# A change to a kernel

A Trainium2 kernel in Tile for eight cores. Each change is traced through the code before it is run; then its result is given, and at the end why.

## The inputs

From the reference program:

~~~python
D_MODEL = 1024
BATCH = 1
SEQ = 256
DEPTH = 2
N_MIXERS = 2
N_NSA_LAYERS = (DEPTH + 1) // 2
N_HG_LAYERS = DEPTH // 2
EPS = 1e-6
ROPE_THETA = 10000.0
NSA_HEADS = 16
NSA_KV_GROUPS = 4
NSA_HPG = NSA_HEADS // NSA_KV_GROUPS
NSA_HEAD_DIM = D_MODEL // NSA_HEADS
NSA_Q_W = NSA_HEADS * NSA_HEAD_DIM
NSA_KV_W = NSA_KV_GROUPS * NSA_HEAD_DIM
NSA_IN = 2 * NSA_Q_W + 6 * NSA_KV_W + 3 * NSA_HEADS
CMP_BLOCK = 32
CMP_STRIDE = 16
CMP_HIDDEN = 4 * NSA_HEAD_DIM
SEL_BLOCK = 64
SEL_TOPK = 16
WINDOW = 512
NSA_QBLOCK = 128
HG_EXPAND = 128
HG_HEADS = D_MODEL // HG_EXPAND
HG_KDIM = HG_EXPAND
HG_VDIM = D_MODEL // HG_HEADS
HG_K_W = HG_HEADS * HG_KDIM
HG_V_W = HG_HEADS * HG_VDIM
HG_IN = 2 * HG_K_W + 2 * HG_V_W
HG_CHUNK = 64
kernel_name = "nsa_hgrn2_interleaved_hybrid"
_drawn_inputs = setup_float32
def setup_float32(seed: int = 0) -> dict:
    key = jax.random.key(0)
    ks = jax.random.split(key, 16)
    nrm = lambda k, shape: jax.random.normal(k, shape, jnp.float32)
    w = lambda k, shape, fan_in: nrm(k, shape) * fan_in ** -0.5
    hd = NSA_HEAD_DIM
    return {
        "x": nrm(ks[0], (BATCH, SEQ, D_MODEL)),
        "norm_w": 1.0 + 0.01 * nrm(ks[1], (DEPTH, D_MODEL)),
        "nsa_w_in": w(ks[2], (N_NSA_LAYERS, D_MODEL, NSA_IN), D_MODEL),
        "nsa_pe_k": 0.02 * nrm(ks[3], (N_NSA_LAYERS, CMP_BLOCK, hd)),
        "nsa_pe_v": 0.02 * nrm(ks[4], (N_NSA_LAYERS, CMP_BLOCK, hd)),
        "nsa_wk1": w(ks[5], (N_NSA_LAYERS, CMP_BLOCK * hd, CMP_HIDDEN), CMP_BLOCK * hd),
        "nsa_wk2": w(ks[6], (N_NSA_LAYERS, CMP_HIDDEN, hd), CMP_HIDDEN),
        "nsa_wv1": w(ks[7], (N_NSA_LAYERS, CMP_BLOCK * hd, CMP_HIDDEN), CMP_BLOCK * hd),
        "nsa_wv2": w(ks[8], (N_NSA_LAYERS, CMP_HIDDEN, hd), CMP_HIDDEN),
        "nsa_w_out": w(ks[9], (N_NSA_LAYERS, NSA_Q_W, D_MODEL), NSA_Q_W),
        "hg_w_in": w(ks[10], (N_HG_LAYERS, D_MODEL, HG_IN), D_MODEL),
        "hg_lb_logits": 0.5 * nrm(ks[11], (DEPTH, HG_K_W)),
        "hg_norm": 1.0 + 0.01 * nrm(ks[12], (N_HG_LAYERS, HG_V_W)),
        "hg_w_out": w(ks[13], (N_HG_LAYERS, HG_V_W, D_MODEL), HG_V_W),
        "final_norm": 1.0 + 0.01 * nrm(ks[14], (D_MODEL,)),
    }
def setup_float32(seed=0):
    import zlib
    import numpy as np
    out = dict(_drawn_inputs(seed))
    spreads = {}
    factors = {'norm_w': 6.819,
     'nsa_pe_k': 8.0,
     'nsa_pe_v': 32.893,
     'hg_norm': 60.462,
     'final_norm': 33.144}
    for name, (base, spread) in spreads.items():
        noise = np.random.default_rng([zlib.crc32(name.encode()), seed]).standard_normal(out[name].shape)
        drawn = base * np.exp(spread * noise) if base else spread * noise
        out[name] = __import__('jax').numpy.asarray(drawn.astype(out[name].dtype))
    for name, factor in factors.items():
        out[name] = (out[name] * factor).astype(out[name].dtype)
    return out
def setup_inputs():
    return {k: jnp.asarray(v).astype(jnp.bfloat16) for k, v in setup_float32(0).items()}
~~~

## The kernel

This version passes the check below. Parts that the changes do not touch are left out, as marked.

~~~python
import numpy as np
import ml_dtypes
import concourse.bass as bass
from concourse import mybir
AF = mybir.ActivationFunctionType
ALU = mybir.AluOpType
AX = mybir.AxisListType
BF = mybir.dt.bfloat16
F32 = mybir.dt.float32
ET = mybir.EngineType
G8 = [list(range(8))]
NEG = -1.0e30
DBG = None
def input_shard_spec():
    return {}
def _consts():
    p = np.arange(128)
    c = {}
# ... lines 19 to 25 stand in the diff
    cos = np.concatenate([np.cos(ang), np.cos(ang)], 1)
    sin = np.concatenate([-np.sin(ang), np.sin(ang)], 1)
    rt = np.zeros((128, 2, 2, 64))
    for tau in range(2):
        rt[:, tau, 0] = cos[128 * tau : 128 * tau + 128]
        rt[:, tau, 1] = sin[128 * tau : 128 * tau + 128]
    n = np.arange(16)
# ... lines 33 to 43 stand in the diff
            for b in range(16):
                tok = 16 * b + 2 * j + par
                sel[j, tok % 128, tok // 128, par * 16 + b] = 1.0
    c["S"] = sel.reshape(1024, 64).astype(ml_dtypes.bfloat16)
    sumsel = (p[:, None] % 16 == n[None, :]).astype(np.float32)
    vm = np.zeros((128, 2))
    for r in range(32):
        vm[r, r // 16] = 1.0
    M = np.zeros((2, 128, 8, 128))
    D = np.zeros((2, 128, 8, 128))
    for tau in range(2):
# ... lines 55 to 66 left out
    assert np.array_equal(M[0, :, 1:], M[1, :, 1:]) and np.array_equal(D[0, :, 1:], D[1, :, 1:])
    fm = np.zeros((128, 5, 32))
# ... lines 69 to 85 left out
def _body(tc, ins, outs):
    nc = tc.nc
    C = _consts()
    dA = nc.inline_tensor(C["A"], name="cst_a")
    dF = nc.inline_tensor(C["F"], name="cst_f")
    dS = nc.inline_tensor(C["S"], name="cst_s")
    dH = nc.inline_tensor(C["H"], name="cst_h")
    dB = nc.inline_tensor(C["B"], name="cst_b")
    NF = C["F"].shape[1]
    NH = C["H"].shape[1]
# ... lines 96 to 99 left out
    sy = nc.sync
# ... lines 101 to 104 left out
    pid = nc.sync.partition_id()
    grp = pid // 2
    def dbg(name, ap):
        if DBG is not None:
            DBG.append(name)
            d = nc.dram_tensor("dbg_" + name, list(ap.shape), ap.dtype, kind="ExternalOutput")
            nc.scalar.dma_start(out=d[tuple(slice(None) for _ in ap.shape)], in_=ap)
    with tc.sbuf_pool(name="sb", bufs=1) as sb, tc.tile_pool(name="ps", bufs=1, space=bass.MemoryType.PSUM) as ps:
        def T(name, shape, dt=BF):
            return sb.tile(list(shape), dt, name=name, tag=name)
        def P(bank, name, shape, dt=F32):
# ... lines 116 to 122 stand in the diff
        act.dma_start(out=xn[:, 1, :], in_=x[0, 128:256, :])
        vec = T("vec", [16, 128])
# ... lines 125 to 145 stand in the diff
        for i, nm_ in enumerate(("nsa_pe_k", "nsa_pe_v")):
            sy.dma_start(
                out=pev[2 * i : 2 * i + 2, :],
                in_=ins[nm_][0].rearrange("c d -> (c d)").rearrange("(a r) -> a r", a=2)[:, bass.ds(pid * 128, 128)],
            )
        wkc = T("wkc", [128, 8, 512])
        sy.dma_start(out=wkc[:, 0:4, :], in_=Wk[:, 0:4, 1024:1536])
        sy.dma_start(out=wkc[:, 4:8, :], in_=Wk[:, 4:8, 1024:1536])
        w1 = T("w1", [128, 2, 2, 256])
        for kv, nm_ in enumerate(("nsa_wk1", "nsa_wv1")):
            sy.dma_start(
# ... lines 157 to 165 stand in the diff
        for kv, nm_ in enumerate(("nsa_wk2", "nsa_wv2")):
            sy.dma_start(out=w2[:, kv, :, :], in_=ins[nm_][0].rearrange("(a p) f -> p a f", p=128))
        cB = T("cB", [128, 18])
        sy.dma_start(out=cB[:], in_=dB[:, :])
        sumsel = cB[:, 0:16]
        xs = T("xs", [128, 256])
        for j in range(4):
            sy.dma_start(out=xs[32 * j : 32 * j + 32, :], in_=x[0, bass.ds(pid * 32, 32), 256 * j : 256 * j + 256])
        lbl = T("lbl", [128, 2, 128])
        gnb = T("gnb", [128, 128])
# ... lines 176 to 182 stand in the diff
            bulk.append(sy.dma_start(out=wo[:, k : k + 2, :], in_=wov[:, k : k + 2, :]))
        whg = T("whg", [128, 4, 8, 128])
        WHv = WH[0].rearrange("(k p) c -> p k c", p=128)
        def load_whg(i, off):
            return sy.dma_start(out=whg[:, i, :, :], in_=WHv[:, :, bass.ds(pid * 128 + off, 128)])
# ... lines 188 to 190 left out
        ld_ch = sy.dma_start(out=cH[:], in_=dH[:, :])
# ... lines 192 to 197 left out
        sy.dma_start(out=gnb[:], in_=ins["hg_norm"][0:1, bass.ds(pid * 128, 128)].to_broadcast([128, 128]))
        for j in range(4):
            sy.dma_start(
                out=fnb[32 * j : 32 * j + 32, :],
                in_=ins["final_norm"][256 * j : 256 * j + 256].unsqueeze(0).to_broadcast([32, 256]),
# ... lines 203 to 206 left out
        for k in range(0, 8, 2):
            wh_loads.append(sy.dma_start(out=wh[:, k : k + 2, :], in_=whv[:, k : k + 2, :]))
        epsb = T("epsb", [128, 1], F32)
        pool.memset(epsb[:], 1e-6)
        zer = T("zer", [128, 512])
        dve.memset(zer[:], 0.0)
        identf = T("identf", [128, 128], F32)
        pool.tensor_copy(identf[:], ident)
# ... lines 215 to 221 stand in the diff
        Dx = T("Dx", [128, 8, 128])
        pool.memset(Dx[:], 0.0)
        pool.tensor_copy(Dx[:, 0, :], ident)
        for l in range(1, 8):
            m = 128 >> l
            pool.tensor_copy(
                Dx[:, l, :].rearrange("p (n two m) -> p n two m", two=2, m=m)[:, :, 0, :],
                ident.rearrange("p (n two m) -> p n two m", two=2, m=m)[:, :, 0, :],
            )
        wjunk = P("H", "wjunk", [128, 512])
        def warm(n, bank=None):
            for _ in range(n):
# ... lines 234 to 246 stand in the diff
        dve.tensor_copy(vT[:], vps[:])
        ss0 = T("ss0", [128, 2], F32)
# ... lines 249 to 270 stand in the diff
                        qkp[tau][:],
                        lhsT=h[:, k, 128 * tau : 128 * tau + 128],
                        rhs=wqk[:, k, :, :].rearrange("p a c -> p (a c)"),
# ... lines 274 to 283 stand in the diff
                r0[:, tau : tau + 1],
# ... lines 285 to 296 stand in the diff
        qkT = T("qkT", [128, 3, 2, 128], F32)
        for tau in range(2):
            src = qkp[tau][:].rearrange("p (a d) -> p a d", a=4)
            dve.tensor_tensor(qc[:, tau, :, :], src, rr[:, tau, 0, :].unsqueeze(1).to_broadcast([128, 4, 64]), ALU.mult)
            for hf in range(2):
                dve.tensor_tensor(
                    qs[:, tau, :, 32 * hf : 32 * hf + 32],
                    src[:, :, 32 - 32 * hf : 64 - 32 * hf],
                    rr[:, tau, 1, 32 * hf : 32 * hf + 32].unsqueeze(1).to_broadcast([128, 4, 32]),
                    ALU.mult,
                )
# ... lines 308 to 318 stand in the diff
        gw = T("gw", [128, 2, 3, 2], F32)
        pr = T("pr", [128, 2, 2, 3, 128])
        def scores(tau):
            nk = 128 * (tau + 1)
            banks = [P("CA"[tau], f"s{tau}0", [128, 2, nk]), P("DB"[tau], f"s{tau}1", [128, 2, nk])]
            if tau == 1:
                for b in range(2):
                    for h in range(2):
                        hp = slice(64 * h, 64 * h + 64)
                        pe.matmul(
                            banks[h][:, b, 0:128], lhsT=qkT[hp, 0, 1, :], rhs=qkT[hp, 1 + b, 0, :], start=True, stop=True,
                            skip_group_check=True,
                        )
            for h in range(2):
                pe.matmul(
                    banks[h][:, :, nk - 128 : nk],
                    lhsT=ident,
                    rhs=causal.unsqueeze(1).to_broadcast([128, 2, 128]),
                    start=True,
                    stop=False,
                    skip_group_check=True,
                )
            for b in range(2):
                for h in range(2):
                    hp = slice(64 * h, 64 * h + 64)
                    pe.matmul(
                        banks[h][:, b, nk - 128 : nk], lhsT=qkT[hp, 0, tau, :], rhs=qkT[hp, 1 + b, tau, :], start=False, stop=True,
                        skip_group_check=True,
                    )
            for h in range(2):
                dve.tensor_reduce(mx[:, tau, h, :], banks[h][:], axis=AX.X, op=ALU.max)
                dve.tensor_scalar(nm[:, tau, h, :], mx[:, tau, h, :], -0.125, None, ALU.mult)
                for b in range(2):
                    dst = pr[:, b, h, 0, :] if tau == 0 else pr[:, b, h, 1:3, :].rearrange("p a k -> p (a k)")
                    act.activation(
                        dst,
                        banks[h][:, b, :],
                        AF.Exp,
                        scale=0.125,
# ... lines 358 to 411 stand in the diff
        szp = T("szp", [128, 2, 128])
        for tau in range(2):
            for k in range(8):
# ... lines 415 to 421 stand in the diff
            pool.tensor_copy(gw[:, tau, :, :], ez[:, tau, 128:134].rearrange("p (h b) -> p b h", b=3))
        ptp0 = P("C", "ptp0", [128, 4, 128], BF)
        pt0 = T("pt0", [128, 4, 128])
        pt1 = T("pt1", [128, 8, 128])
        for h in range(2):
            for b in range(2):
                pe.transpose(ptp0[:, 2 * h + b, :], pr[:, b, h, 0, :], ident)
        dve.tensor_copy(pt0[:], ptp0[:])
        for h in range(2):
            ptp1 = P("DA"[h], f"ptp1{h}", [128, 4, 128], BF)
            for b in range(2):
# ... lines 433 to 511 stand in the diff
        ogp = P("B", "ogp", [128, 256])
        for tau in range(2):
            for bs in (slice(1, 3), slice(0, 1)):
                dve.reciprocal(cf[:, tau, bs, :], ls[:, tau, bs, :])
                dve.tensor_tensor(cf[:, tau, bs, :], cf[:, tau, bs, :], gw[:, tau, bs, :], ALU.mult)
                nb = bs.stop - bs.start
                for b in range(bs.start, bs.stop):
                    (dve if b == 0 else pool).tensor_tensor(
                        szc[:, tau, b, :, :],
                        szp[:, tau, :].rearrange("p (h d) -> p h d", h=2),
                        cf[:, tau, b, :].unsqueeze(2).to_broadcast([128, 2, 64]),
                        ALU.mult,
                    )
        for tau in range(2):
            op_ = P("EF"[tau], f"op{tau}", [128, 3, 2, 64])
            for b in range(2):
                for h in range(2):
                    ap = op_[:, 1 + b, h, :]
                    if tau == 0:
                        pe.matmul(ap, lhsT=pt0[:, 2 * h + b, :], rhs=vsb[:, 0, b, :], start=True, stop=True, skip_group_check=True)
                    else:
                        for a in range(2):
                            pe.matmul(
                                ap, lhsT=pt1[:, 4 * h + 2 * b + a, :], rhs=vsb[:, a, b, :], start=a == 0, stop=a == 1,
                                skip_group_check=True,
# ... lines 537 to 542 left out
        for tau in range(2):
            for b in range(3):
                pe.matmul(
# ... lines 546 to 550 left out
                    skip_group_check=True,
# ... lines 552 to 556 left out
        with tc.collective(replica_groups=G8, shared_outs=[ogr[:]], sems=1) as cc:
            (recv,) = cc.sems
            inc = cc.remote_dma_broadcast_einops(ogr[:], ogT[:], remote_sem=recv, rearrange="R p S t -> S p R t")
            cc.wait_inc(recv, inc, acquire=[ogr[:]])
        def out_proj(bank, name, src, w, warmn):
            warm(warmn)
            y = P(bank, name, [128, 256])
            for r in range(8):
                for j in range(4):
                    pe.matmul(
                        y[32 * j : 32 * j + 32, :],
                        lhsT=src[:, r, :],
# ... lines 569 to 571 left out
                        skip_group_check=True,
                    )
            return y
        def row_rstd(name, bank, src, n):
            junk = T("junk_" + name, [128, 256], F32)
            ss = T("ss_" + name, [128, 1], F32)
            act.activation(junk[:], src, AF.Square, accum_out=ss[:])
            sp = P(bank, "sp_" + name, [128, 1])
            pe.matmul(sp[:], lhsT=pat[:], rhs=ss[:], start=True, stop=True)
            ln = T("ln_" + name, [128, 1], F32)
            act.activation(ln[:], sp[:], AF.Ln, scale=1.0 / n, bias=epsb[:])
            r = T("r_" + name, [128, 1], F32)
            act.activation(r[:], ln[:], AF.Exp, scale=-0.5)
            return r
        y1 = out_proj("A", "y1", ogr, wo, 5)
# ... lines 587 to 598 stand in the diff
            h1Ts[:],
            hTp[:].rearrange("p c (j t) -> p c j t", j=4),
# ... lines 601 to 616 stand in the diff
                (inst.ins if hasattr(inst, "ins") else inst).name,
                mybir.DependencyInfo(mybir.DependencyClass.Sync, mybir.DependencyReason.DATA),
                reason="load after the exchange",
            )
        gate(bulk[0], h1e)
# ... lines 622 to 624 left out
        dve.tensor_tensor(dl[:], lbl[:, 0, :], lbl[:, 1, :], ALU.subtract)
        dve.tensor_scalar(dl[:], dl[:], 40.0, -40.0, ALU.min, ALU.max)
        dle = T("dle", [128, 128], F32)
        act.activation(dle[:], dl[:], AF.Exp)
        act.activation(dle[:], dle[:], AF.Ln, bias=1.0)
        lb = T("lb", [128, 128], F32)
        act.activation(lb[:], dle[:], AF.Exp, scale=-1.0)
        lnb = T("lnb", [128, 128], F32)
        dve.tensor_tensor(lnb[:], dl[:], dle[:], ALU.subtract)
        halT = T("halT", [128, 8, 8, 32])
        for j in range(4):
            dst = halT[:, 2 * j : 2 * j + 2, :, :]
            src = hal[:, :, :, j, :].rearrange("p r c t -> p c r t")
            if j < 3:
                dve.tensor_copy(dst, src)
            else:
                for c2 in range(2):
                    act.copy(dst[:, c2], src[:, c2])
        def hT(k, tau):
            return halT[:, k, 4 * tau : 4 * tau + 4, :].rearrange("p r t -> p (r t)")
        warm(10)
        fp = [P("A", "fp0", [128, 128]), P("B", "fp1", [128, 128])]
# ... lines 647 to 655 stand in the diff
                for k in range(8):
                    pe.matmul(izp[:, tau, :, :], lhsT=hT(k, tau), rhs=whg[:, 2:4, k, :], start=k == 0, stop=k == 7)
        fc = T("fc", [128, 2, 128], F32)
        fe = T("fe", [128, 2, 128], F32)
        fL = T("fL", [128, 2, 128], F32)
        t2 = T("t2", [128, 2, 128], F32)
        L2 = T("L2", [128, 2, 128], F32)
        u = T("u", [128, 2, 128], F32)
# ... lines 664 to 670 stand in the diff
            act.activation(L2[:, tau, :], t2[:, tau, :], AF.Ln, bias=1.0)
# ... lines 672 to 695 stand in the diff
                if tau == 1 and half == 0:
                    pe.matmul(xp[:, 0, :], lhsT=lgf[:, 1, :], rhs=M1, start=True, stop=True, skip_group_check=True)
                    pe.matmul(xp[:, 1:4, :], lhsT=lgf[:, 1, :], rhs=Mx[:, 1:4, :], start=True, stop=False, skip_group_check=True)
                    pe.matmul(xp[:, 1:4, :], lhsT=lnk[:, 1, :], rhs=Dx[:, 1:4, :], start=False, stop=True, skip_group_check=True)
                else:
# ... lines 701 to 706 stand in the diff
        xd = P("G", "xd", [128, 2, 128])
        for tau in range(2):
# ... lines 709 to 716 stand in the diff
        warm(2)
        ac = P("C", "ac", [128, 3, 128])
        pe.matmul(ac[:, 2, :], lhsT=E[:, 0, 0, :], rhs=Q[:, 1, 0, :], start=True, stop=True, skip_group_check=True)
        pe.matmul(ac[:, 0:2, :], lhsT=zer[:, 0:128], rhs=zer[:, 0:256], start=True, stop=False, skip_group_check=True)
        acs = T("acs", [128, 3, 128])
        for tau in range(2):
            for li, m in ((1, 64), (2, 32), (3, 16)):
                for s0 in range(0, 128, 2 * m):
                    pe.matmul(
                        ac[s0 : s0 + m, tau, s0 + m : s0 + 2 * m],
                        lhsT=E[:, tau, li, s0 : s0 + m],
# ... lines 728 to 730 left out
                        skip_group_check=True,
                    )
        act.copy(acs[:], ac[:])
# ... lines 734 to 742 left out
        for tau in range(2):
# ... lines 744 to 755 left out
        for tau in range(2):
# ... lines 757 to 766 left out
        for tau in range(2):
# ... lines 768 to 773 left out
        with tc.collective(replica_groups=G8, shared_outs=[o2r[:]], sems=1) as cc:
            (recv,) = cc.sems
            inc = cc.remote_dma_broadcast_einops(o2r[:], o2T[:], remote_sem=recv, rearrange="R p S t -> S p R t")
            cc.wait_inc(recv, inc, acquire=[o2r[:]])
# ... lines 778 to 784 left out
        with tc.collective(replica_groups=G8, shared_outs=[oal[:]], sems=1) as cc:
            (recv,) = cc.sems
            inc = cc.remote_dma_broadcast_einops(oal[:], ob[:], remote_sem=recv, repeat="R p f -> S p R f")
            cc.wait_inc(recv, inc, acquire=[oal[:]])
# ... lines 789 to 791 left out
~~~

## The check

Each version is built for the chip and then run in the instruction-level simulator with its race detector on. The run must end, and the outputs must be finite and agree with the reference within bounds. A version can fail by a data race, a semaphore race, a deadlock, NaN or inf, wrong values, a read of memory that it has not written, or a refusal by the build. The simulator fills memory that was never written with NaN and refuses most reads of bytes that still belong to an earlier tile. Tile gives a tile its slot at its first write; tiles of one tag take their slots in the order in which the code first writes them, while other ready work may be reordered; a deadlock over slots is found when the kernel is built.

## Change 1, to the kernel above

~~~diff
--- before.py
+++ after.py
@@ -19,7 +19,12 @@
     ident = np.eye(128)
     causal = np.where(p[None, :] <= p[:, None], 0.0, NEG)
     pat = (p[:, None] % 32 == p[None, :] % 32) * 1.0
-    c["A"] = np.concatenate([ident, causal, pat], 1).astype(ml_dtypes.bfloat16)
+    cm = np.zeros((128, 2, 2, 16))
+    for tau in range(2):
+        tt = 128 * tau + p
+        n = np.arange(16)
+        cm[:, tau] = np.where((16 * n[None, :] + 31 <= tt[:, None]) & (n[None, :] < 15), 0.0, NEG)[:, None, :]
+    c["A"] = np.concatenate([ident, causal, pat, cm.reshape(128, 64)], 1).astype(ml_dtypes.bfloat16)
     inv = 10000.0 ** (-np.arange(32) / 32.0)
     t = np.arange(256)
     ang = t[:, None] * inv[None, :]
@@ -33,11 +38,7 @@
     angc = (16.0 * n + 31)[None, :] * inv[:, None]
     cc = np.tile(np.cos(angc), (4, 1))
     sc = np.concatenate([-np.sin(angc), np.sin(angc)] * 2, 0)
-    cm = np.zeros((128, 2, 16))
-    for tau in range(2):
-        tt = 128 * tau + p
-        cm[:, tau] = np.where((16 * n[None, :] + 31 <= tt[:, None]) & (n[None, :] < 15), 0.0, NEG)
-    c["F"] = np.concatenate([rt.reshape(128, -1), cc, sc, cm.reshape(128, -1)], 1).astype(np.float32)
+    c["F"] = np.concatenate([rt.reshape(128, -1), cc, sc, (p[:, None] // 32 == np.arange(4)[None, :]) * 1.0], 1).astype(np.float32)
     sel = np.zeros((8, 128, 2, 32))
     for j in range(8):
         for par in range(2):
@@ -116,7 +117,7 @@
             return ps.tile(list(shape), dt, name=name, tag="bank" + bank)
         xn = T("xn", [128, 2, 1024])
         act.dma_start(out=xn[:, 0, :], in_=x[0, 0:128, :])
-        cA = T("cA", [128, 384])
+        cA = T("cA", [128, 448])
         act.dma_start(out=cA[:], in_=dA[:, :])
         ident = cA[:, 0:128]
         causal = cA[:, 128:256]
@@ -125,21 +126,6 @@
         act.dma_start(out=vec[:], in_=ins["norm_w"][:, :].rearrange("l (k p) -> (l k) p", p=128))
         act.preload_act_table_set("natural_log_exp_and_others")
         Wk = W[0].rearrange("(k p) c -> p k c", p=128)
-        wqk = T("wqk", [128, 8, 4, 64])
-        wks = Wk
-        for kh in range(2):
-            ks_ = slice(4 * kh, 4 * kh + 4)
-            sy.dma_start(
-                out=wqk[:, ks_, 0:2, :].rearrange("p k a c -> p k (a c)"), in_=Wk[:, ks_, bass.ds(pid * 128, 128)]
-            )
-            for b in range(2):
-                sy.dma_start(out=wqk[:, ks_, 2 + b, :], in_=Wk[:, ks_, bass.ds(grp * 64 + 1536 + 512 * b, 64)])
-        cF = T("cF", [128, NF], F32)
-        sy.dma_start(out=cF[:], in_=dF[:, :])
-        rope = cF[:, 0:256].rearrange("p (t a d) -> p t a d", t=2, a=2)
-        cosc = cF[:, 256:272]
-        sinc = cF[:, 272:288]
-        cmask = cF[:, 288:320].rearrange("p (t n) -> p t n", t=2)
         selt = T("selt", [128, 2, 32])
         sy.dma_start(out=selt[:].rearrange("p a b -> p (a b)"), in_=dS[bass.ds(pid * 128, 128), :])
         pev = T("pev", [4, 128])
@@ -157,9 +143,24 @@
                 out=w1[:, kv, :, :],
                 in_=ins[nm_][0].rearrange("(a r) f -> r a f", a=2)[bass.ds(pid * 128, 128), :, :],
             )
+        wqk = T("wqk", [128, 8, 4, 64])
+        for kh in range(2):
+            ks_ = slice(4 * kh, 4 * kh + 4)
+            sy.dma_start(
+                out=wqk[:, ks_, 0:2, :].rearrange("p k a c -> p k (a c)"), in_=Wk[:, ks_, bass.ds(pid * 128, 128)]
+            )
+            for b in range(2):
+                sy.dma_start(out=wqk[:, ks_, 2 + b, :], in_=Wk[:, ks_, bass.ds(grp * 64 + 1536 + 512 * b, 64)])
+        cF = T("cF", [128, NF], F32)
+        sy.dma_start(out=cF[:], in_=dF[:, :])
+        rope = cF[:, 0:256].rearrange("p (t a d) -> p t a d", t=2, a=2)
+        cosc = cF[:, 256:272]
+        sinc = cF[:, 272:288]
+        rmask = cF[:, 288:292]
+        bulk = []
         wvz = T("wvz", [128, 8, 262])
         for b in range(2):
-            sy.dma_start(out=wvz[:, :, 64 * b : 64 * b + 64], in_=Wk[:, :, bass.ds(grp * 64 + 1792 + 512 * b, 64)])
+            bulk.append(sy.dma_start(out=wvz[:, :, 64 * b : 64 * b + 64], in_=Wk[:, :, bass.ds(grp * 64 + 1792 + 512 * b, 64)]))
         sy.dma_start(out=wvz[:, :, 128:256], in_=Wk[:, :, bass.ds(pid * 128 + 2608, 128)])
         sy.dma_start(out=wvz[:, :, 256:262], in_=Wk[:, :, bass.ds(pid * 6 + 2560, 6)])
         w2 = T("w2", [128, 2, 2, 64])
@@ -176,7 +177,6 @@
         fnb = T("fnb", [128, 256])
         for l in range(2):
             sy.dma_start(out=lbl[:, l, :], in_=ins["hg_lb_logits"][l : l + 1, bass.ds(pid * 128, 128)].to_broadcast([128, 128]))
-        bulk = []
         wo = T("wo", [128, 8, 1024])
         wov = ins["nsa_w_out"][0].rearrange("(k p) c -> p k c", p=128)
         for k in range(0, 8, 2):
@@ -215,7 +215,7 @@
         pat = T("pat", [128, 128], F32)
         pool.tensor_copy(pat[:], cA[:, 256:384])
         vbd = T("vbd", [32, 2, 64])
-        kbd = T("kbd", [128, 2, 16], F32)
+        kbd = T("kbd", [128, 2, 2, 16], F32)
         pool.memset(kbd[:], 0.0)
         klr = T("klr", [128, 2, 2, 4, 2, 16])
         pool.memset(klr[:], 0.0)
@@ -234,13 +234,12 @@
                 pe.matmul(wjunk[:], lhsT=zer[:, 0:128], rhs=zer[:], start=True, stop=True)
         warm(7)
         xT = [P("ABEF"[i], f"xT{i}", [128, 2, 256], BF) for i in range(4)]
-        xr = T("xr", [128, 8, 256])
         hi = T("hi", [128, 8, 256])
         lo = T("lo", [128, 8, 256])
         vps = P("G", "vps", [128, 16], BF)
         for tau in range(2):
             for k in range(8):
-                pe.transpose(xT[k // 2][:, k % 2, 128 * tau : 128 * tau + 128], xn[:, tau, 128 * k : 128 * k + 128], ident)
+                pe.transpose(xT[k % 4][:, k // 4, 128 * tau : 128 * tau + 128], xn[:, tau, 128 * k : 128 * k + 128], ident)
             if tau == 0:
                 pe.transpose(vps[:], vec[:], ident[0:16, 0:16])
         vT = T("vT", [128, 16], F32)
@@ -249,22 +248,55 @@
         sq = T("sq", [128, 2, 1024])
         act.activation(sq[:, 0, :], xn[:, 0, :], AF.Square, accum_out=ss0[:, 0:1])
         dve.scalar_tensor_tensor(sq[:, 1, :], xn[:, 1, :], 1.0, xn[:, 1, :], ALU.mult, ALU.mult, accum_out=ss0[:, 1:2])
-        for i in range(4):
-            act.copy(xr[:, 2 * i : 2 * i + 2, :], xT[i][:])
-            for k in (2 * i, 2 * i + 1):
-                if k < 4:
-                    pool.tensor_scalar(hi[:, k, :], xr[:, k, :], vT[:, k : k + 1], None, ALU.mult)
-                else:
-                    dve.tensor_scalar(hi[:, k, :], xr[:, k, :], vT[:, k : k + 1], None, ALU.mult)
-                dve.scalar_tensor_tensor(lo[:, k, :], xr[:, k, :], vT[:, k : k + 1], hi[:, k, :], ALU.mult, ALU.subtract)
         ms0 = T("ms0", [128, 2], F32)
         r0 = T("r0", [128, 2], F32)
         nr0 = T("nr0", [128, 2], F32)
         act.activation(ms0[:], ss0[:], AF.Ln, scale=1.0 / 1024, bias=epsb[:])
         act.activation(r0[:], ms0[:], AF.Exp, scale=-0.5)
         act.activation(nr0[:], r0[:], AF.Copy, scale=-1.0)
+        with tc.high_priority():
+            selr = T("selr", [128, 2, 32])
+            for tau in range(2):
+                dve.tensor_scalar(selr[:, tau, :], selt[:, tau, :], r0[:, tau : tau + 1], None, ALU.mult)
+            hsp = P("G", "hsp", [128, 8, 32])
+            for k in range(8):
+                for tau in range(2):
+                    pe.matmul(hsp[:, k, :], lhsT=xn[:, tau, 128 * k : 128 * k + 128], rhs=selr[:, tau, :], start=tau == 0, stop=tau == 1)
+            hs = T("hs", [128, 8, 32])
+            dve.tensor_tensor(hs[:], hsp[:], vT[:, 0:8].unsqueeze(2).to_broadcast([128, 8, 32]), ALU.mult)
+            pvp = P("C", "pvp", [128, 4], BF)
+            pe.transpose(pvp[:], pev[:], ident[0:4, 0:4])
+            peT = T("peT", [128, 4], F32)
+            dve.tensor_copy(peT[:], pvp[:])
+            kcp = P("G", "kcp", [128, 2, 2, 2, 16])
+            for kv in range(2):
+                for gp in range(2):
+                    for k in range(8):
+                        pe.matmul(
+                            kcp[:, kv, gp, :, :].rearrange("p a b -> p (a b)"),
+                            lhsT=wkc[:, k, 256 * kv + 128 * gp : 256 * kv + 128 * gp + 128],
+                            rhs=hs[:, k, :],
+                            start=k == 0,
+                            stop=k == 7,
+                        )
+            kcs = T("kcs", [128, 2, 2, 2, 16])
+            act.copy(kcs[:], kcp[:])
+            klr6 = klr[:].rearrange("p a v (gp g2) u b -> p a (v gp) g2 u b", g2=2)
+            for par in range(2):
+                for g2 in range(2):
+                    for a in range(2):
+                        src = kcs[64 * g2 : 64 * g2 + 64, :, :, par, a:16].rearrange("p v gp b -> p (v gp) b")
+                        src = src.unsqueeze(2).to_broadcast([64, 4, 2, 16 - a])
+                        dst = klr6[64 * par : 64 * par + 64, a, :, g2, :, 0 : 16 - a]
+                        (pool if (g2, a) == (1, 1) else dve).tensor_copy(dst, src)
+            peb = T("peb", [128, 4, 128])
+            pool.tensor_copy(peb[:], peT[:].unsqueeze(2).to_broadcast([128, 4, 128]))
+        for k in range(8):
+            src = xT[k % 4][:, k // 4, :]
+            act.activation(hi[:, k, :], src, AF.Copy, scale=vT[:, k : k + 1])
+            dve.scalar_tensor_tensor(lo[:, k, :], src, vT[:, k : k + 1], hi[:, k, :], ALU.mult, ALU.subtract)
         qkp = [P("C", "qkp0", [128, 256]), P("D", "qkp1", [128, 256])]
-        for k in range(8):
+        def qkproj(k):
             for i, h in enumerate((hi, lo)):
                 for tau in range(2):
                     pe.matmul(
@@ -274,10 +306,32 @@
                         start=(k == 0 and i == 0),
                         stop=(k == 7 and i == 1),
                     )
-        selr = T("selr", [128, 2, 32])
+        for k in range(4):
+            qkproj(k)
+        with tc.high_priority():
+            h1p = P("G", "h1p", [128, 2, 256])
+            for kv in range(2):
+                for a in range(2):
+                    pe.matmul(h1p[:, kv, :], lhsT=peb[:, 2 * kv + a, :], rhs=w1[:, kv, a, :], start=a == 0, stop=False)
+                for a in range(2):
+                    pe.matmul(
+                        h1p[:, kv, :],
+                        lhsT=klr[:, a, kv, :, :, :].rearrange("p g u b -> p (g u b)"),
+                        rhs=w1[:, kv, a, :],
+                        start=False,
+                        stop=a == 1,
+                    )
+            h1s = T("h1s", [128, 512])
+            h1r = T("h1r", [128, 512])
+            h1e = act.copy(h1s[:], h1p[:].rearrange("p a b -> p (a b)"))
+        with tc.collective(replica_groups=G8, shared_outs=[h1r[:]], sems=1) as cc:
+            (recv,) = cc.sems
+            inc = cc.remote_dma_broadcast_einops(h1r[:], h1s[:], remote_sem=recv, rearrange="R (S b) f -> S (R b) f")
+            cc.wait_inc(recv, inc, acquire=[h1r[:]])
+        for k in range(4, 8):
+            qkproj(k)
         rr = T("rr", [128, 2, 2, 64], F32)
         for tau in range(2):
-            dve.tensor_scalar(selr[:, tau, :], selt[:, tau, :], r0[:, tau : tau + 1], None, ALU.mult)
             dve.tensor_scalar(
                 rr[:, tau, :, :].rearrange("p a d -> p (a d)"),
                 rope[:, tau, :, :].rearrange("p a d -> p (a d)"),
@@ -285,12 +339,6 @@
                 None,
                 ALU.mult,
             )
-        hsp = P("G", "hsp", [128, 8, 32])
-        for k in range(8):
-            for tau in range(2):
-                pe.matmul(hsp[:, k, :], lhsT=xn[:, tau, 128 * k : 128 * k + 128], rhs=selr[:, tau, :], start=tau == 0, stop=tau == 1)
-        hs = T("hs", [128, 8, 32])
-        dve.tensor_tensor(hs[:], hsp[:], vT[:, 0:8].unsqueeze(2).to_broadcast([128, 8, 32]), ALU.mult)
         qc = T("qc", [128, 2, 4, 64], F32)
         qs = T("qs", [128, 2, 4, 64], F32)
         qkd = T("qkd", [128, 2, 3, 2, 64], F32)
@@ -308,11 +356,11 @@
             dve.tensor_tensor(qkd[:, tau, 0, :, :], qc[:, tau, 0:2, :], qs[:, tau, 0:2, :], ALU.add)
             dve.tensor_tensor(qkd[:, tau, 1:3, 0, :], qc[:, tau, 2:4, :], qs[:, tau, 2:4, :], ALU.add)
             pool.tensor_tensor(qkd[:, tau, 1:3, 1, :], qc[:, tau, 2:4, :], qs[:, tau, 2:4, :], ALU.add)
-        for tau in range(2):
+        def transp(tau):
             pT = P("AB"[tau], f"pT{tau}", [128, 3, 128])
             for i in range(3):
                 pe.transpose(pT[:, i, :], qkd[:, tau, i, :, :].rearrange("p a d -> p (a d)"), identf[:])
-            (dve.tensor_copy if tau == 0 else act.copy)(qkT[:, :, tau, :], pT[:])
+            act.copy(qkT[:, :, tau, :], pT[:])
         mx = T("mx", [128, 2, 2, 2], F32)
         nm = T("nm", [128, 2, 2, 2], F32)
         ls = T("ls", [128, 2, 3, 2], F32)
@@ -358,54 +406,10 @@
                         bias=nm[:, tau, h, b : b + 1],
                         accum_out=ls[:, tau, 1 + b, h : h + 1],
                     )
+        transp(0)
         scores(0)
-        pvp = P("E", "pvp", [128, 4], BF)
-        pe.transpose(pvp[:], pev[:], ident[0:4, 0:4])
-        peT = T("peT", [128, 4], F32)
-        dve.tensor_copy(peT[:], pvp[:])
-        kcp = P("G", "kcp", [128, 2, 2, 2, 16])
-        for kv in range(2):
-            for gp in range(2):
-                for k in range(8):
-                    pe.matmul(
-                        kcp[:, kv, gp, :, :].rearrange("p a b -> p (a b)"),
-                        lhsT=wkc[:, k, 256 * kv + 128 * gp : 256 * kv + 128 * gp + 128],
-                        rhs=hs[:, k, :],
-                        start=k == 0,
-                        stop=k == 7,
-                    )
-        kcs = T("kcs", [128, 2, 2, 2, 16])
-        act.copy(kcs[:], kcp[:])
-        klr6 = klr[:].rearrange("p a v (gp g2) u b -> p a (v gp) g2 u b", g2=2)
-        for par in range(2):
-            for g2 in range(2):
-                for a in range(2):
-                    src = kcs[64 * g2 : 64 * g2 + 64, :, :, par, a:16].rearrange("p v gp b -> p (v gp) b")
-                    src = src.unsqueeze(2).to_broadcast([64, 4, 2, 16 - a])
-                    dst = klr6[64 * par : 64 * par + 64, a, :, g2, :, 0 : 16 - a]
-                    (pool if (g2, a) == (1, 1) else dve).tensor_copy(dst, src)
-        peb = T("peb", [128, 4, 128])
-        pool.tensor_copy(peb[:], peT[:].unsqueeze(2).to_broadcast([128, 4, 128]))
+        transp(1)
         scores(1)
-        h1p = P("G", "h1p", [128, 2, 256])
-        for kv in range(2):
-            for a in range(2):
-                pe.matmul(h1p[:, kv, :], lhsT=peb[:, 2 * kv + a, :], rhs=w1[:, kv, a, :], start=a == 0, stop=False)
-            for a in range(2):
-                pe.matmul(
-                    h1p[:, kv, :],
-                    lhsT=klr[:, a, kv, :, :, :].rearrange("p g u b -> p (g u b)"),
-                    rhs=w1[:, kv, a, :],
-                    start=False,
-                    stop=a == 1,
-                )
-        h1s = T("h1s", [128, 512])
-        h1r = T("h1r", [128, 512])
-        h1e = act.copy(h1s[:], h1p[:].rearrange("p a b -> p (a b)"))
-        with tc.collective(replica_groups=G8, shared_outs=[h1r[:]], sems=1) as cc:
-            (recv,) = cc.sems
-            inc = cc.remote_dma_broadcast_einops(h1r[:], h1s[:], remote_sem=recv, rearrange="R (S b) f -> S (R b) f")
-            cc.wait_inc(recv, inc, acquire=[h1r[:]])
         vzp = [P("E", "vz0", [128, 262]), P("F", "vz1", [128, 262])]
         vsb = T("vsb", [128, 2, 2, 64])
         ez = T("ez", [128, 2, 134], F32)
@@ -415,7 +419,7 @@
                 pe.matmul(vzp[tau][:], lhsT=hi[:, k, 128 * tau : 128 * tau + 128], rhs=wvz[:, k, :], start=k == 0, stop=k == 7)
             act.activation(ez[:, tau, :], vzp[tau][:, 128:262], AF.Exp, scale=nr0[:, tau : tau + 1])
             dve.tensor_scalar(vsb[:, tau, :, :].rearrange("p b d -> p (b d)"), vzp[tau][:, 0:128], r0[:, tau : tau + 1], None, ALU.mult)
-            pool.tensor_scalar(ez[:, tau, :], ez[:, tau, :], 1.0e17, 1.0, ALU.min, ALU.add)
+            dve.tensor_scalar(ez[:, tau, :], ez[:, tau, :], 1.0e17, 1.0, ALU.min, ALU.add)
             act.activation(ez[:, tau, :], ez[:, tau, :], AF.Ln)
             act.activation(ez[:, tau, :], ez[:, tau, :], AF.Exp, scale=-1.0)
             dve.scalar_tensor_tensor(szp[:, tau, :], vzp[tau][:, 128:256], r0[:, tau : tau + 1], ez[:, tau, 0:128], ALU.mult, ALU.mult)
@@ -433,79 +437,83 @@
                 for a in range(2):
                     pe.transpose(ptp1[:, 2 * b + a, :], pr[:, b, h, 1 + a, :], ident)
             (dve.tensor_copy, act.copy)[h](pt1[:, 4 * h : 4 * h + 4, :], ptp1[:])
-        h1T = P("G", "h1T", [128, 4, 16])
-        for i in range(4):
-            pe.matmul(h1T[:, i, :], lhsT=h1r[:, 128 * i : 128 * i + 128], rhs=sumsel, start=True, stop=True)
-        thh = T("thh", [128, 4, 16], F32)
-        act.activation(thh[:], h1T[:], AF.Exp, scale=-1.0)
-        dve.tensor_scalar(thh[:], thh[:], 1.0e17, 1.0, ALU.min, ALU.add)
-        act.activation(thh[:], thh[:], AF.Ln)
-        act.activation(thh[:], thh[:], AF.Exp, scale=-1.0)
-        hsi = T("hsi", [128, 4, 16])
-        dve.tensor_tensor(hsi[:], thh[:], h1T[:], ALU.mult)
         w2d = T("w2d", [128, 2, 2, 2, 64])
         for dup in range(2):
             pool.tensor_copy(w2d[:, :, 0, dup, :], w2[:, 0, :, :])
             for hf in range(2):
                 pool.tensor_copy(w2d[:, :, 1, dup, 32 * hf : 32 * hf + 32], w2[:, 0, :, 32 - 32 * hf : 64 - 32 * hf])
-        cmp = P("G", "cmp", [128, 2, 64])
-        for sw in range(2):
+        with tc.high_priority():
+            h1T = P("G", "h1T", [128, 4, 16])
+            for i in range(4):
+                pe.matmul(h1T[:, i, :], lhsT=h1r[:, 128 * i : 128 * i + 128], rhs=sumsel, start=True, stop=True)
+            thh = T("thh", [128, 4, 16], F32)
+            act.activation(thh[:], h1T[:], AF.Exp, scale=-1.0)
+            dve.tensor_scalar(thh[:], thh[:], 1.0e17, 1.0, ALU.min, ALU.add)
+            act.activation(thh[:], thh[:], AF.Ln)
+            act.activation(thh[:], thh[:], AF.Exp, scale=-1.0)
+            hsi = T("hsi", [128, 4, 16])
+            dve.tensor_tensor(hsi[:], thh[:], h1T[:], ALU.mult)
+            cmp = P("G", "cmp", [128, 2, 64])
+            for sw in range(2):
+                for kt in range(2):
+                    pe.matmul(
+                        cmp[:, 0, 16 * sw : 16 * sw + 16],
+                        lhsT=w2d[:, kt, sw, :, :].rearrange("p u d -> p (u d)"),
+                        rhs=hsi[:, kt, :],
+                        start=kt == 0,
+                        stop=kt == 1,
+                    )
+            hsd = T("hsd", [128, 2, 2, 16])
+            for dup in range(2):
+                pool.tensor_copy(hsd[:, :, dup, :], hsi[:, 2:4, :])
             for kt in range(2):
                 pe.matmul(
-                    cmp[:, 0, 16 * sw : 16 * sw + 16],
-                    lhsT=w2d[:, kt, sw, :, :].rearrange("p u d -> p (u d)"),
-                    rhs=hsi[:, kt, :],
+                    cmp[0:32, 1, :],
+                    lhsT=hsd[:, kt, :, :].rearrange("p u b -> p (u b)"),
+                    rhs=w2[:, 1, kt, :],
                     start=kt == 0,
                     stop=kt == 1,
                 )
-        hsd = T("hsd", [128, 2, 2, 16])
-        for dup in range(2):
-            pool.tensor_copy(hsd[:, :, dup, :], hsi[:, 2:4, :])
-        for kt in range(2):
+            for i, tb in enumerate((cosc, sinc)):
+                for h in range(2):
+                    hp = slice(64 * h, 64 * h + 64)
+                    dve.tensor_tensor(kbd[hp, i, h, :], cmp[hp, 0, 16 * i : 16 * i + 16], tb[hp, :], ALU.mult)
+            dve.tensor_tensor(
+                vbd[:],
+                cmp[0:32, 1, :].unsqueeze(1).to_broadcast([32, 2, 64]),
+                cB[0:32, 16:18].unsqueeze(2).to_broadcast([32, 2, 64]),
+                ALU.mult,
+            )
+            scp = P("G", "scp", [128, 2, 2, 16])
             pe.matmul(
-                cmp[0:32, 1, :],
-                lhsT=hsd[:, kt, :, :].rearrange("p u b -> p (u b)"),
-                rhs=w2[:, 1, kt, :],
-                start=kt == 0,
-                stop=kt == 1,
-            )
-        kca = T("kca", [128, 2, 16], F32)
-        dve.tensor_tensor(kca[:, 0, :], cmp[:, 0, 0:16], cosc, ALU.mult)
-        dve.tensor_tensor(kca[:, 1, :], cmp[:, 0, 16:32], sinc, ALU.mult)
-        for h in range(2):
-            dve.tensor_tensor(
-                kbd[64 * h : 64 * h + 64, h, :], kca[64 * h : 64 * h + 64, 0, :], kca[64 * h : 64 * h + 64, 1, :], ALU.add
-            )
-        dve.tensor_tensor(
-            vbd[:],
-            cmp[0:32, 1, :].unsqueeze(1).to_broadcast([32, 2, 64]),
-            cB[0:32, 16:18].unsqueeze(2).to_broadcast([32, 2, 64]),
-            ALU.mult,
-        )
-        scp = P("G", "scp", [128, 2, 2, 16])
-        for tau in range(2):
-            pe.matmul(
-                scp[:, tau, :, :].rearrange("p h n -> p (h n)"),
-                lhsT=qkT[:, 0, tau, :],
-                rhs=kbd[:].rearrange("p h n -> p (h n)"),
-                start=True,
-                stop=True,
-            )
-        scm = T("scm", [128, 2, 2, 16], F32)
-        dve.tensor_tensor(scm[:], scp[:], cmask.unsqueeze(2).to_broadcast([128, 2, 2, 16]), ALU.add)
-        mc = T("mc", [128, 2, 2], F32)
-        dve.tensor_reduce(mc[:], scm[:], axis=AX.X, op=ALU.max)
-        dve.tensor_scalar(mc[:], mc[:], -1.0e28, None, ALU.max)
-        dve.tensor_tensor(scm[:], scm[:], mc[:].unsqueeze(3).to_broadcast([128, 2, 2, 16]), ALU.subtract)
-        pc = T("pc", [128, 2, 2, 16])
-        act.activation(pc[:], scm[:], AF.Exp, scale=0.125)
-        dve.tensor_reduce(ls[:, :, 0, :], pc[:], axis=AX.X, op=ALU.add)
-        dve.tensor_scalar(ls[:, :, 0, :], ls[:, :, 0, :], 1.0e-20, None, ALU.max)
-        pcp = P("G", "pcp", [32, 2, 128], BF)
-        for tau in range(2):
-            pe.transpose(pcp[:, tau, :], pc[:, tau, :, :].rearrange("p h n -> p (h n)"), ident)
-        pcT = T("pcT", [32, 2, 128])
-        act.copy(pcT[:], pcp[:])
+                scp[:].rearrange("p t h n -> p (t h n)"), lhsT=ident, rhs=cA[:, 384:448], start=True, stop=False, skip_group_check=True
+            )
+            for tau in range(2):
+                for i in range(2):
+                    pe.matmul(
+                        scp[:, tau, :, :].rearrange("p h n -> p (h n)"),
+                        lhsT=qkT[:, 0, tau, :],
+                        rhs=kbd[:, i, :, :].rearrange("p h n -> p (h n)"),
+                        start=False,
+                        stop=i == 1,
+                        skip_group_check=True,
+                    )
+            mc = T("mc", [128, 2, 2], F32)
+            dve.tensor_reduce(mc[:], scp[:], axis=AX.X, op=ALU.max)
+            dve.tensor_scalar(mc[:], mc[:], -1.0e28, -0.125, ALU.max, ALU.mult)
+            pc = T("pc", [128, 2, 2, 16])
+            for tau in range(2):
+                for h in range(2):
+                    act.activation(
+                        pc[:, tau, h, :], scp[:, tau, h, :], AF.Exp, scale=0.125, bias=mc[:, tau, h : h + 1],
+                        accum_out=ls[:, tau, 0, h : h + 1],
+                    )
+            dve.tensor_scalar(ls[:, :, 0, :], ls[:, :, 0, :], 1.0e-20, None, ALU.max)
+            pcp = P("G", "pcp", [32, 2, 128], BF)
+            for tau in range(2):
+                pe.transpose(pcp[:, tau, :], pc[:, tau, :, :].rearrange("p h n -> p (h n)"), ident)
+            pcT = T("pcT", [32, 2, 128])
+            act.copy(pcT[:], pcp[:])
         cf = T("cf", [128, 2, 3, 2], F32)
         szc = T("szc", [128, 2, 3, 2, 64])
         og3 = T("og3", [128, 2, 3, 2, 64])
@@ -587,12 +595,11 @@
         x1 = T("x1", [128, 256], F32)
         dve.tensor_tensor(x1[:], y1[:], xs[:], ALU.add)
         dbg("x1", x1[:])
-        r1 = row_rstd("r1", "G", x1[:], 1024)
-        h1n = T("h1n", [128, 256])
-        dve.tensor_scalar(h1n[:], x1[:], r1[:], None, ALU.mult)
+        x1b = T("x1b", [128, 256])
+        dve.tensor_copy(x1b[:], x1[:])
         hTp = P("C", "hTp", [128, 2, 128], BF)
         for c2 in range(2):
-            pe.transpose(hTp[:, c2, :], h1n[:, 128 * c2 : 128 * c2 + 128], ident)
+            pe.transpose(hTp[:, c2, :], x1b[:, 128 * c2 : 128 * c2 + 128], ident)
         h1Ts = T("h1Ts", [128, 2, 4, 32])
         g1 = vT[:, 8:16].rearrange("p (j c) -> p c j", c=2)
         hev = dve.tensor_tensor(
@@ -601,16 +608,26 @@
             g1.unsqueeze(3).to_broadcast([128, 2, 4, 32]),
             ALU.mult,
         )
+        r1 = row_rstd("r1", "G", x1[:], 1024)
         hal = T("hal", [128, 8, 2, 4, 32])
-        with tc.collective(replica_groups=G8, shared_outs=[hal[:]], sems=1) as cc:
-            (recv,) = cc.sems
+        rsl = T("rsl", [128, 8, 2])
+        with tc.collective(replica_groups=G8, shared_outs=[hal[:], rsl[:]], sems=2) as cc:
+            recv, recv2 = cc.sems
             inc = cc.remote_dma_broadcast_einops(
                 hal[:].rearrange("p r c j t -> p r (c j t)"),
                 h1Ts[:].rearrange("p c j t -> p (c j t)"),
                 remote_sem=recv,
                 repeat="R p f -> S p R f",
             )
+            inc2 = cc.remote_dma_broadcast_einops(rsl[:], r1[:].bitcast(BF), remote_sem=recv2, repeat="R p f -> S p R f")
             cc.wait_inc(recv, inc, acquire=[hal[:]])
+            cc.wait_inc(recv2, inc2, acquire=[rsl[:]])
+        rs1 = T("rs1", [128, 2], F32)
+        rsm = T("rsm", [128, 2, 4], F32)
+        dve.tensor_tensor(
+            rsm[:], rsl[:].bitcast(F32).rearrange("p (a j) b -> p a (j b)", a=2), rmask.unsqueeze(1).to_broadcast([128, 2, 4]), ALU.mult
+        )
+        dve.tensor_reduce(rs1[:], rsm[:], axis=AX.X, op=ALU.add)
         def gate(dma, inst):
             tc.add_manual_dep(
                 dma.ins if hasattr(dma, "ins") else dma,
@@ -647,9 +664,10 @@
         for tau in range(2):
             for k in range(8):
                 pe.matmul(fp[tau][:], lhsT=hT(k, tau), rhs=whg[:, 0, k, :], start=k == 0, stop=k == 7)
-        qp = P("C", "qp", [128, 256])
-        for k in range(8):
-            pe.matmul(qp[:], lhsT=whg[:, 1, k, :], rhs=halT[:, k, :, :].rearrange("p r t -> p (r t)"), start=k == 0, stop=k == 7)
+        qp = P("C", "qp", [128, 2, 128])
+        for tau in range(2):
+            for k in range(8):
+                pe.matmul(qp[:, tau, :], lhsT=hT(k, tau), rhs=whg[:, 1, k, :], start=k == 0, stop=k == 7)
         izp = P("D", "izp", [128, 2, 2, 128])
         def proj_iz():
             for tau in range(2):
@@ -664,7 +682,7 @@
         lnk = T("lnk", [128, 2, 128])
         lgf = T("lgf", [128, 2, 128])
         for tau in range(2):
-            fcl = dve.tensor_scalar(fc[:, tau, :], fp[tau][:], -40.0, None, ALU.max)
+            fcl = dve.tensor_scalar(fc[:, tau, :], fp[tau][:], rs1[:, tau : tau + 1], -40.0, ALU.mult, ALU.max)
             act.activation(fe[:, tau, :], fc[:, tau, :], AF.Exp, scale=-1.0)
             act.activation(fL[:, tau, :], fe[:, tau, :], AF.Ln, bias=1.0)
             dve.tensor_tensor(t2[:, tau, :], fe[:, tau, :], lb[:], ALU.mult)
@@ -672,24 +690,33 @@
             pool.tensor_tensor(u[:, tau, :], lnb[:], fc[:, tau, :], ALU.subtract)
             dve.tensor_tensor(lgf[:, tau, :], L2[:, tau, :], fL[:, tau, :], ALU.subtract)
             dve.tensor_tensor(lnk[:, tau, :], u[:, tau, :], fL[:, tau, :], ALU.subtract)
-        def sigmoid(name, src, shape):
-            c = T(name + "_c", shape, F32)
-            dve.tensor_scalar(c[:], src, -40.0, None, ALU.max)
-            e = T(name + "_e", shape, F32)
+        def sigmoid(name, src):
+            c = T(name + "_c", [128, 2, 128], F32)
+            e = T(name + "_e", [128, 2, 128], F32)
+            sg = T(name + "_s", [128, 2, 128], F32)
+            for tau in range(2):
+                dve.tensor_scalar(c[:, tau, :], src(tau), rs1[:, tau : tau + 1], -40.0, ALU.mult, ALU.max)
             act.activation(e[:], c[:], AF.Exp, scale=-1.0)
-            sg = T(name + "_s", shape, F32)
             act.activation(e[:], e[:], AF.Ln, bias=1.0)
             act.activation(sg[:], e[:], AF.Exp, scale=-1.0)
             return c, sg
         gate(wh_loads[0], fcl)
-        qcl, qsg = sigmoid("q", qp[:], [128, 256])
+        qcl, qsg = sigmoid("q", lambda tau: qp[:, tau, :])
+        qn = T("qn", [128, 2, 128])
+        dve.tensor_tensor(qn[:], qcl[:], qsg[:], ALU.mult)
         qsil = T("qsil", [128, 2, 128])
-        dve.tensor_tensor(qsil[:].rearrange("p a b -> p (a b)"), qcl[:], qsg[:], ALU.mult)
         proj_iz()
+        def q_transposes():
+            qtp = P("C", "qtp", [128, 2, 128], BF)
+            for tau in range(2):
+                pe.transpose(qtp[:, tau, :], qn[:, tau, :], ident)
+            act.copy(qsil[:], qtp[:])
         E = T("E", [128, 2, 8, 128])
         Q = T("Q", [128, 2, 8, 128])
         Ed = T("Ed", [128, 2, 128])
         for half in range(2):
+            if half == 1:
+                q_transposes()
             for tau in range(2):
                 xp = P("EFAB"[2 * half + tau], f"xp{half}{tau}", [128, 4, 128])
                 lv = slice(4 * half, 4 * half + 4)
@@ -701,6 +728,9 @@
                     pe.matmul(xp[:], lhsT=lgf[:, tau, :], rhs=Mx[:, lv, :], start=True, stop=False, skip_group_check=True)
                     pe.matmul(xp[:], lhsT=lnk[:, tau, :], rhs=Dx[:, lv, :], start=False, stop=True, skip_group_check=True)
                 act.activation(E[:, tau, lv, :], xp[:], AF.Exp)
+        for half in range(2):
+            for tau in range(2):
+                lv = slice(4 * half, 4 * half + 4)
                 dve.tensor_tensor(
                     Q[:, tau, lv, :], E[:, tau, lv, :], qsil[:, tau, :].unsqueeze(1).to_broadcast([128, 4, 128]), ALU.mult
                 )
@@ -709,8 +739,9 @@
             pe.matmul(xd[:, tau, :], lhsT=lnk[:, tau, :], rhs=ident, start=True, stop=True)
         act.activation(Ed[:], xd[:], AF.Exp)
         vh = T("vh", [128, 2, 128])
-        act.copy(vh[:], izp[:, :, 0, :])
-        zc, zsg = sigmoid("z", izp[:, :, 1, :], [128, 2, 128])
+        for tau in range(2):
+            dve.tensor_scalar(vh[:, tau, :], izp[:, tau, 0, :], rs1[:, tau : tau + 1], None, ALU.mult)
+        zc, zsg = sigmoid("z", lambda tau: izp[:, tau, 1, :])
         pool.tensor_tensor(zc[:], zc[:], gnb[:].unsqueeze(1).to_broadcast([128, 2, 128]), ALU.mult)
         szg = T("szg", [128, 2, 128])
         pool.tensor_tensor(szg[:], zc[:], zsg[:], ALU.mult)
~~~

### Trace

1. Hunks in order.
 - `_consts` A: the compressed mask, duplicated per head, becomes 64 bf16 columns of `c["A"]`.
 - `_consts` F: loses the mask, gains a 4-column `p // 32` selector.
 - `cA` is 448 wide.
 - `wqk` and `cF` loads move behind the `w1` loads; `cmask` goes, `rmask` comes.
 - `bulk` starts at the `wvz` loads.
 - `kbd` becomes [128,2,2,16].
 - `xr` goes; `xT` is indexed `k % 4`, `k // 4` (banks A, B, E, F).
 - The `selr` to `peb` chain moves forward at high priority (banks G, C); `pvp` moves from E to C; `hi` and `lo` read PSUM.
 - `qkproj` is split around `h1p` (G) and the first exchange.
 - Transposes become `transp(tau)` (A, B).
 - `ez` clamp goes from Pool to DVE.
 - `scp` is masked by PE; softmax uses ACT with `accum_out`.
 - The second exchange sends unnormalised `hal` plus `rsl` on two semaphores; `rs1` scales later.
 - `qp` is token-major, and `qtp` (C) transposes it; `Q` gets its own loop; `vh` and `sigmoid` scale by `rs1`.

2. Constants. `c["A"]` has 128+128+128+64 = 448 columns, matching `T("cA", [128, 448])`; `cA[:, 384:448]` is the mask. `cm[:, tau]` is [128,2,16], filled from [128,1,16], so flattening gives order (tau, head, n), the order of `"p t h n -> p (t h n)"`. `c["F"]` has 256+16+16+4 = 292; `rmask = cF[:, 288:292]` ends at 292, and `NF` follows the shape. Both agree.

3. Load order and the gate. `gate(bulk[0], h1e)` now holds the first `wvz` load until the `h1s` copy. Could `h1e` need something behind that load on the SP queue? Its chain reads `xn`, `cA` and `vec` (ACT queue), then `selt`, `pev`, `wkc` and `w1`, all on SP ahead of `wvz`. The `qkproj(0..3)` matmuls traced before `h1p` read `wqk`, also ahead. Behind the gate are `wvz`, `w2`, `cB`, `xs`, `wo` and others; first printed readers are the `vzp` matmuls, `w2d` and `sumsel`, all after `h1e`. There is no cycle through this edge. Lines 622 to 624, where further gates may stand, are left out.

4. Transposed input. For k=0 the write is `xT[0][:,0]`, for k=5 `xT[1][:,1]`, for k=7 `xT[3][:,1]`; the read `xT[k % 4][:, k // 4, :]` uses the same pair, and both taus fill 256 columns. The bf16 transposes have even runs. `act.activation(hi..., AF.Copy, scale=vT[:, k : k + 1])` takes a per-partition fp32 scale, which the Trainium skill (ScalarE: Activation LUTs) allows as a pointer operand, and ScalarE may read bf16 from PSUM. `lo` has a single PSUM tensor input; `hi` is SBUF and `vT` is a pointer scalar. ACT and DVE both visit one bank, but these are tile accesses in a same-bank pair, ordered by Tile.

5. The forward chain. `selr` needs `r0`, written just above from `ms0` and `ss0`. `hsp` finishes its k groups one after another, so each `start` leaves only completed sums behind. `klr` was zeroed earlier by Pool and `peb` reads `peT`, from `pvp`. Bank G order up to `pcp` is `vps`, `hsp`, `kcp`, `h1p`, `h1T`, `cmp`, `scp`, `pcp`; each is drained by `vT`, `hs`, `kcs`, `h1s`, `hsi`, the `kbd`/`vbd` products, the `pc` activations and `pcT` without needing a successor. Bank C order up to `ptp0` is `pvp`, `qkp0`, `s00`, `ptp0`; `pvp` is released by `dve.tensor_copy(peT[:], pvp[:])`. Can high priority invert a bank? First writes keep code order, and no tile's release depends on a later tile of its own tag.

6. Split projection. `qkproj(k)` keeps `start` at k=0 and `stop` at k=7, with `h1p` matmuls between k=3 and k=4. `h1p` is in G while the open groups are in C and D, so no zero region overlaps. Within G, kv=0 completes before kv=1 starts. Bias matmuls for a=0,1 begin the group and the `klr` pair ends it, the same sum as before the move.

7. Transposes and scores. Order is pT0 (A), s00 (C), s01 (D), pT1 (B), s10 (A), s11 (B). A holds xT0 then pT0 then s10; pT0 leaves by `act.copy(qkT[:, :, 0, :])`. `scores(1)` reads both taus of `qkT`, and both copies are traced first.

8. Compressed scores. Does splitting the rope sum across `kbd[:, 0]` and `kbd[:, 1]` preserve it? The blocks hold the cosine and sine products; `scp` accumulates q times each, equal to q times their sum. Off-diagonal heads remain zero from `pool.memset(kbd[:], 0.0)`. The mask matmul starts all 64 columns; four matmuls with `start=False` add to 32-column halves, the bits set by the mask matmul. Mask values are finite, so identity zeros produce no NaN. `mc` is max(m, -1e28) times -0.125, and exp(0.125·s + mc) matches the former difference. A fully masked row gives 0.125·(-1e30)+1.25e27, whose exponential is 0; `ls` is then lifted to 1e-20. `accum_out` writes four fp32 columns before that clamp.

9. Second exchange. `r1[:].bitcast(BF)` is [128,2], `rsl` [128,8,2], or eight fp32 words per partition. Two broadcasts use `recv` and `recv2`, with separate `wait_inc` for `hal` and `rsl`; no wait can be met by the other's increment. `rsl` is read only afterwards. Does the selector pick the right token? `r1` at partition 32j+t is token t's value, repeated over j by `pat`. Output partition p of tau holds token 128·tau+p, so core 4·tau+p//32 and t=p%32. p=70, tau=1 needs core 6, t=6; `rmask[70]` selects j=2, core 4+2=6, and the row 70%32=6 agrees. `rs1` is thus correct, summed in fp32.

10. Where the scale lands. `hal` lacks rstd, so every projection must recover it. f uses `rs1` then max -40; `q` and `z` do so in `sigmoid`; v does so in `vh`. All four use `hT(k, tau)` as stationary operand, so tokens lie on partitions and a [128,1] scalar is the right axis. The gain `g1` stays before the exchange. `x1b` is ordinary-sized bf16, rounded as `h1n` was.

11. Q path. `Q` needs channels on partitions. `qn` is [token, channel]; `pe.transpose(qtp[:, tau, :], qn[:, tau, :], ident)` yields [channel, token], copied to `qsil`. `q_transposes()` runs at half=1, and every `Q` write is in the later loop, so no unwritten read arises. In C, `qp` (read by the two clamps) precedes `qtp`, then `ac`; `qtp` has 128 even bf16 elements per run. `xp` remains in E, F, A, B and all four `E` groups precede `Q`.

12. Remaining operands. The `ez` clamp on DVE is SBUF to SBUF. The `kbd` multiplies read PSUM and SBUF at the same 64h start. Removed names `xr`, `kca`, `scm`, `cmask` and `h1n` have no remaining printed reader. `xr` frees 4096 bytes per partition, more than the new tiles take.

13. Forecast: no fault found. The riskiest new access is the masked `rsl` read for `rs1`, closed by `cc.wait_inc(recv2, inc2, acquire=[rsl[:]])` and the index check of step 9; next is the moved gate, closed by the SP load order. Residual doubt lies in builder acceptance of the two-semaphore collective and in the left-out gates. A pass is the expected outcome.

Verdict before the run: it passes the check (chance of passing: 82 in 100).

### Result

The version produced NaN or inf.

~~~text
concourse.bass_interp.WorkerFailure: Worker process crashed during simulation: 3 (exit code 1)
Worker 3 raised bass_rust.NonfiniteError: r_r1_661 has 8 nan elements, 3.125%
~~~

## Trying a fix

Worker 3 reports 8 NaN elements, 3.125%, in `r_r1_661`. 8 is 3.125% of 256, but `r` has only 128 fp32 elements, so the count belongs to the [128,2] view `r1[:].bitcast(BF)`, which the `inc2` line sends. Each finite fp32 rstd is read there as two bf16 numbers. Its low 16 mantissa bits become a NaN when bits 14 to 7 are all one and the rest are not zero. `pat` gives each of 32 tokens four copies, so 8 NaNs are two such tokens. The rstd itself need not be NaN. A repair can send the value as a number of its own dtype: fp32 source and fp32 `rsl`, which keeps the exact bytes and drops the bitcast at the read. No other printed broadcast bitcasts its source.

~~~diff
--- before.py
+++ after.py
@@ -611,5 +611,5 @@
         r1 = row_rstd("r1", "G", x1[:], 1024)
         hal = T("hal", [128, 8, 2, 4, 32])
-        rsl = T("rsl", [128, 8, 2])
+        rsl = T("rsl", [128, 8, 1], F32)
         with tc.collective(replica_groups=G8, shared_outs=[hal[:], rsl[:]], sems=2) as cc:
             recv, recv2 = cc.sems
@@ -620,5 +620,5 @@
                 repeat="R p f -> S p R f",
             )
-            inc2 = cc.remote_dma_broadcast_einops(rsl[:], r1[:].bitcast(BF), remote_sem=recv2, repeat="R p f -> S p R f")
+            inc2 = cc.remote_dma_broadcast_einops(rsl[:], r1[:], remote_sem=recv2, repeat="R p f -> S p R f")
             cc.wait_inc(recv, inc, acquire=[hal[:]])
             cc.wait_inc(recv2, inc2, acquire=[rsl[:]])
@@ -626,5 +626,5 @@
         rsm = T("rsm", [128, 2, 4], F32)
         dve.tensor_tensor(
-            rsm[:], rsl[:].bitcast(F32).rearrange("p (a j) b -> p a (j b)", a=2), rmask.unsqueeze(1).to_broadcast([128, 2, 4]), ALU.mult
+            rsm[:], rsl[:].rearrange("p (a j) b -> p a (j b)", a=2), rmask.unsqueeze(1).to_broadcast([128, 2, 4]), ALU.mult
         )
         dve.tensor_reduce(rs1[:], rsm[:], axis=AX.X, op=ALU.add)
~~~

The source is now [128,1] fp32, whose values are finite rstds, and `rsl` holds the same 32 bytes per partition, so no half word is read as a number. The shape at the `rsm` read is what the bitcast gave. The new risks are that the broadcast refuses fp32 or a last dimension of one, and a second fault in the scaling by `rs1` or the query transposes, which the stop may have hidden. Both look modest. Chance of passing: 82 in 100.

The patched version passed the check.

The run confirms that this check accepts the broadcast with fp32 operands, on one set of inputs; the patched version was not run on a chip. The patch only quiets the check: the same 4 bytes per partition travel, on the same semaphores. It gives up nothing of the change. The first try's "and the rest are not zero" is too wide: bits 6 to 0 must not all be zero, since bit 15 is the sign and alone leaves an infinity.

## Why change 1 failed

The rule, read from the message and borne out by the run, is that finiteness is tested in the dtype in which an instruction names its operand. Before the change no printed line named `r1` as bf16: `h1n` took it as an fp32 scalar, and the exchange sent bf16 tiles under their own dtype.

On a chip only the checker objects: source and destination are both bf16, and the Trainium skill (DMA: Bandwidth & Descriptors) speaks of a cast only where they differ, so the copy moves the bits and `rsl[:].bitcast(F32)` restores them (not run).

The trace in hindsight. Step 9 went wrong. It wrote "`r1[:].bitcast(BF)` is [128,2], `rsl` [128,8,2], or eight fp32 words per partition", checked shapes, semaphores and token index, and took the view as harmless without asking what bf16 values the halves spell. A bf16 exponent of all ones comes up about once in 256 patterns, and eight cores hold 256 tokens, so a hit was more likely than not. Step 13 named the masked read of `rsl`, which this broadcast fills, the riskiest access but closed it with ordering and indices, which do not bear on values.

A lesser slip: steps 1 and 9 call the `hal` exchange the second. Among the printed collectives it is the third, after `h1r` and `ogr`. Step 8's care over NaN covered only the mask matmul.

To carry over. When a change passes fp32 data through an instruction under a bf16 bitcast, check whether the low halves can spell NaN or inf, because this simulator tests finiteness in the viewed dtype even where the instruction only copies bytes.
